# A change to a kernel

A Trainium2 kernel in raw Bass. Each change is traced through the code before it is run; then its result is given, and at the end why.

## The inputs

From the reference program:

~~~python
D_MODEL = 1024
BATCH = 1
SEQ = 1024
DEPTH = 1
PLE_DIM = 256
D_CONF = D_MODEL // 2
D_SC = D_MODEL // 2
N_GROUPS_CONF = 8
N_GROUPS_SC = 8
CONF_KERNEL = 31
SC_KERNEL = 3
FFN_KERNEL = 3
D_FF = 2816
EPS = 1e-6
W_IN_COLS = 2 * D_CONF + 3 * D_SC + 2 * D_MODEL
GRID_W = 64
CTX_LEN = 256
D_MIX = D_MODEL
D_ATTN = D_MIX // 2
D_POOL = D_MIX - D_ATTN
MLA_HEADS = 4
QK_NOPE_DIM = 128
QK_ROPE_DIM = 64
QK_HEAD_DIM = QK_NOPE_DIM + QK_ROPE_DIM
V_HEAD_DIM = D_ATTN // MLA_HEADS
Q_LORA_RANK = 256
KV_LORA_RANK = 128
ROPE_AXIS_DIM = QK_ROPE_DIM // 2
ROPE_BASE = 10000.0
POOL_WINDOWS = (2, 4, 8, 16)
POOL_GROUPS = len(POOL_WINDOWS)
POOL_GROUP_DIM = D_POOL // POOL_GROUPS
Q_BLOCK = 128
NORM_EPS = 1e-6
OFF_CQ = 0
OFF_CKV = OFF_CQ + Q_LORA_RANK
OFF_KR = OFF_CKV + KV_LORA_RANK
OFF_GA = OFF_KR + QK_ROPE_DIM
OFF_PIN = OFF_GA + D_ATTN
OFF_GP = OFF_PIN + D_POOL
D_IN_PROJ = OFF_GP + D_POOL
_drawn_inputs = setup_inputs
def setup_inputs(seed=0):
    out = dict(first_inputs(seed))
    for name, value in second_inputs(seed + 1).items():
        if name != "x":
            out[name + "_2"] = value
    return out
def setup_inputs(seed=0):
    import zlib
    import numpy as np
    out = dict(_drawn_inputs(seed))
    spreads = {}
    factors = {'b_gate': 8.0,
     'conv_a_b': 4.79,
     'ln_a_g': 3.21,
     'ln_a_b': 8.0,
     'conv_f_b': 6.214,
     'g_ple': 7.987,
     'ctx_2': 8.0,
     'c_ctx_2': 8.0,
     'b_mod_2': 5.488,
     'norm_g_2': 3.107,
     'q_lora_g_2': 8.0,
     'w_uq_2': 4.478,
     'kv_lora_g_2': 8.0,
     'q_norm_g_2': 8.0,
     'k_norm_g_2': 8.0,
     'pool_scale_2': 4.412}
    for name, (base, spread) in spreads.items():
        noise = np.random.default_rng([zlib.crc32(name.encode()), seed]).standard_normal(out[name].shape)
        drawn = base * np.exp(spread * noise) if base else spread * noise
        out[name] = __import__('jax').numpy.asarray(drawn.astype(out[name].dtype))
    for name, factor in factors.items():
        out[name] = (out[name] * factor).astype(out[name].dtype)
    return out
~~~

## The kernel

This version passes the check below. Parts that the changes do not touch are left out, as marked.

~~~python
import concourse.bass as bass
from concourse import mybir
from contextlib import ExitStack
F32 = mybir.dt.float32
F32R = mybir.dt.float32r
ALU = mybir.AluOpType
ACT = mybir.ActivationFunctionType
AX = mybir.AxisListType
P = 128
S = 1024
D = 1024
KD = D // P
H = 512
# ... lines 14 to 25 left out
HEADS, NOPE, ROPE, VD = 4, 128, 64, 128
# ... lines 27 to 41 left out
for _b, _bin in enumerate(ROWS):
    _at = _b * P
    for _name, _n in _bin:
        COL[_name] = _at
        _at += _n
SLABS = {}
# ... lines 48 to 54 stand in the diff
_at = 0
# ... lines 56 to 62 stand in the diff
GLU_PAIRS, SHORT_PAIRS = range(0, 3), range(3, 9)
def win_kind(p):
    if p in GLU_PAIRS:
# ... lines 66 to 94 left out
WIN_PRODUCTS = len(WIN_AT)
# ... lines 96 to 98 left out
for _p, _n in enumerate(((0, 2, 0), (5, 3, 0), (5, 3, 0), (5, 3, 2), (2, 3, 2), (4, 3, 0), (4, 3, 2), (2, 3, 2), (4, 3, 0),
                         (5, 4, 0), (5, 4, 0), (5, 4, 0), (5, 4, 0), (5, 4, 0), (5, 3, 0), (4, 2, 0), (0, 0, 0))):
    TAP_ENDS[_p] = (_at, _at + _n[0], _at + _n[0] + _n[1], _at + sum(_n))
    _at += sum(_n)
assert _at == 4 * TAPS_A
GOES_ON = {"kn_pe": ("win_done", WIN_PRODUCTS), "p_scaled": ("win_split", WIN_PRODUCTS), "kn_hi": ("win_hi", WIN_PRODUCTS),
# ... lines 105 to 110 stand in the diff
    def __add__(self, k):
        return Lin(self.c + k, self.n, self.i)
    def val(self, k=0):
        return self.c + k + self.n * self.i if self.n else self.c + k
    def half(self):
        return self.c // 2 + (self.n // 2) * self.i if self.n else self.c // 2
    @property
    def slot(self):
        assert self.n % 2 == 0
        return self.c % 2
# ... lines 121 to 123 left out
def build_program(nc, A, out, ydram, fdram, gdram, sdram):
    KB4 = 4096
    TB = 4160
    def at(name, shape, dtype, offset):
        return nc.alloc_sbuf_tensor_at(name, shape, dtype, offset=offset)
# ... lines 129 to 134 left out
    o_xbl = o_xbh + 8 * KB4
    o_r = o_xbl + 8 * KB4
    o_rbc = o_r + 8 * KB4
    o_c = o_rbc + KB4
    o_t = o_c + 3648
    o_ex = o_t + 4 * TB
    assert o_ex + 3 * KB4 <= nc.sbuf_usable_end
    raw = at("raw", [P, 2, 1024], F32, o_raw)
    whi = at("whi", [P, 2, 1024], F32R, o_whi)
    wlo = at("wlo", [P, 2, 1024], F32R, o_wlo)
    XAh = at("xa_hi", [P, 8, S], F32R, o_xah)
    XAl = at("xa_lo", [P, 8, S], F32R, o_xal)
# ... lines 147 to 149 left out
    ident = at("ident", [P, P], F32, o_c)
# ... lines 151 to 154 left out
    mod_sb = at("mod_sb", [P, 24, 2], F32, o_c + 3200)
    rotm = at("rotm", [ROPE, ROPE], F32, o_c + 3392)
    T = [at(f"t{k}", [P, TB // 4], F32, o_t + k * TB) for k in range(4)]
    rbc = at("rbc", [P, S], F32, o_rbc)
# ... lines 159 to 167 left out
    wraw2 = at("w_in_raw_1", [P, 4, S], F32, o_xal)
    wsum2 = at("w_in_sums", [P, 4, S], F32, o_xah)
# ... lines 170 to 195 left out
    ga = at("silu_gate_a", [P, HEADS, S], F32, o_xal)
# ... lines 197 to 228 left out
    csq = at("cos_sin_q", [P, S], F32, o_xbh + 62464)
    PTh = at("pt_hi", [P, KT, 2 * P], F32R, o_xah)
    rkbc = at("k_scale_bc", [P, NKEY], F32, o_xah + KT * 2 * P * 4)
# ... lines 232 to 239 stand in the diff
    sems = {}
    def sem(name):
        name = GOES_ON[name][0] if name in GOES_ON else name
        if name not in sems:
            sems[name] = nc.alloc_semaphore(name)
        return sems[name]
    def pair(job, a=0, b=1024, p=P):
        return PS[0:p, 1024 * job.slot + a:1024 * job.slot + b]
    def x_pair(job):
        return PS[:, ST + 1024 * job.slot:ST + 1024 * (job.slot + 1)]
    def f32(ap):
        return ap.bitcast(F32)
# ... lines 252 to 260 left out
    pair_free = [sem("pair_free0"), sem("pair_free1")]
    job_done, split_done, slab_begun = sem("job_done"), sem("split_done"), sem("slab_begun")
# ... lines 263 to 281 left out
        elif n in (2, 3, 5):
# ... lines 283 to 326 left out
    S_PLACE, A_PLACE = ((4, H), (0, 0)), ((0, H), (4, 0))
# ... lines 328 to 330 left out
    def gate_in(r):
        at_first = (64 * 9, 64 * 8, stored(16), stored(15))[r % 4]
# ... lines 333 to 338 stand in the diff
        return pair_free[job.slot], job.half() + 1
    def settle(engine):
        engine.wait_ge(sem("consts_in"), 48)
    def sync_program(sp):
        def load(slab, dst_cols, src, first=False):
            if not first:
                sp.wait_ge(split_done, slab.val(-1))
            sp.dma_start(dst_cols, src).then_inc(raw_in[slab.slot], 16)
        def slab8(slab, w, c, first=False):
            load(slab, raw[:, slab.slot, :].rearrange("p (k n) -> p k n", n=P),
                 w[:, ds(c, P)].rearrange("(k p) n -> p k n", p=P), first)
# ... lines 350 to 353 left out
        L = Lin(SLABS["glu"])
        def x_rows(t, n, arrived):
            sp.dma_start(xn[:, t:t + n, :], A["x"][0, t * P:(t + n) * P, :].rearrange("(t p) f -> p t f", p=P)).then_inc(sem(arrived), 16)
        x_rows(0, 1, "load_in0")
        sp.dma_start(gbc[:, :], A["g_mix"][0:1, :].to_broadcast([P, D])).then_inc(sem("consts_in"), 16)
# ... lines 359 to 373 left out
        def win_store(p):
            kind, t = win_kind(p), win_tile(p)
            to = sdram if kind == "b" else gdram
# ... lines 377 to 421 left out
        def x_columns_in(m):
            c0 = H if m >= 4 else 0
# ... lines 424 to 460 left out
        def f_store(src, t):
            sp.wait_ge(sem("f_ready"), t + 1)
            to = fdram[t] if isinstance(t, int) else fdram[ds(t, 1)].rearrange("o p n -> (o p) n")
# ... lines 464 to 514 left out
        def rows_until(j):
            to = mod_rows_at(j // 8, j % 8).stop + 1
# ... lines 517 to 535 left out
        L = Lin(SLABS["mla_in"])
# ... lines 537 to 541 left out
        L = Lin(SLABS["ga"])
# ... lines 543 to 549 left out
        L = Lin(SLABS["pin"])
# ... lines 551 to 559 left out
        def head_slab(h):
# ... lines 561 to 564 left out
            sp.dma_start(q2[:, :, 0:QH],
                         w_q[:, h * QH:(h + 1) * QH].rearrange("(k p) n -> p k n", p=P)).then_inc(sem(f"head_w{h % 2}"), 16)
            pairs = w_q[:, h * QH + NOPE:(h + 1) * QH].rearrange("(k p) (a u j) -> p k a u j", p=P, u=2, j=16)
            for k in range(2):
                swap = q2[:, k, QH:2 * P].rearrange("p (a u j) -> p a u j", u=2, j=16)
                for u in range(2):
                    sp.dma_start(swap[:, :, u, :], pairs[:, k, :, 1 - u, :]).then_inc(sem(f"head_w{h % 2}"), 16)
            if h % 2 == 0:
                sp.dma_start(src[:, 5 * P:7 * P].rearrange("p (g n) -> p g n", n=VD),
                             w_kv[:, h * 2 * P:(h + 2) * 2 * P].rearrange("p (g n) -> p g n", n=2 * P)[:, :, NOPE:NOPE + VD]
                             ).then_inc(sem(f"head_w{h % 2}"), 16)
# ... lines 576 to 578 left out
        sp.dma_start(csq[:, :], A["rope_q"]).then_inc(sem("rope_in"), 16)
        head_slab(2)
        head_slab(3)
# ... lines 582 to 597 stand in the diff
        def split(slab, first=False, lag=0, hi=None, lo=None, n=1024, low=True):
            src = raw[:, slab.slot, 0:n]
            if hi is None:
                hi, lo = whi[:, slab.slot, :], wlo[:, slab.slot, :]
            elif len(hi.shape) == 3:
                src = src.rearrange("p (k n) -> p k n", k=hi.shape[1])
            pool.wait_ge(raw_in[slab.slot], (slab.half() + 1) * 16)
            if not first:
                pool.wait_ge(slab_begun, slab.val(-lag))
            nc.gpsimd.tensor_tensor(small[:, 106 + slab.slot:107 + slab.slot], ones[:, 0:1], ones[:, 0:1], ALU.mult)
            nc.gpsimd.tensor_scalar(hi, src, 1.0, 0.0, ALU.mult, ALU.add).then_inc(sem("split_hi"), 1)
            if not low:
                return
            pool.wait_ge(sem("split_hi"), slab.val(1))
            nc.gpsimd.tensor_tensor(lo, src, f32(hi), ALU.subtract).then_inc(split_done, 1)
# ... lines 613 to 616 left out
        for t in range(5):
            cols = slice(t * P, (t + 1) * P)
            pool.wait_ge(pair_free[t % 2], t // 2 + 1)
# ... lines 620 to 623 left out
        for g in range(WIN_PRODUCTS):
            p, k = WIN_OF[g]
            slot, cols = win_ring(g)
# ... lines 627 to 633 left out
            if k == 5 and p:
                pool.wait_ge(sem("win_sum"), 2 * p + 2)
                pool.wait_ge(sem("win_split"), WIN_AT[p - 1, 3] + 1)
                nc.gpsimd.tensor_tensor(win_sum(p, 3), win_raw(p, 1), win_sum(p, 1), ALU.subtract).then_inc(sem("win_sum3"), 1)
# ... lines 638 to 640 left out
        split(Lin(SLABS["mix_b"] + 1))
        def comb_split(q, u, n):
            g = 7 * u + n
            cols, s = ring(g % 4)
            pool.wait_ge(sem("st_hi"), q * 28 + (g + 1))
            nc.gpsimd.tensor_tensor(wlo[:, s, cols], comb_source(u, n), f32(whi[:, s, cols]), ALU.subtract).then_inc(sem("st_split"), 1)
        def f_low(c):
            hi, lo = f_parts(c)
            for k in (2, 3) if c == 1 else range(4):
                pool.wait_ge(sem("f_hi"), f_base(c) + k + 1)
                nc.gpsimd.tensor_tensor(lo[:, k, :], fraw[FSLOT[c]][:, k, :], f32(hi[:, k, :]), ALU.subtract).then_inc(sem("f_lo"), 1)
# ... lines 652 to 658 stand in the diff
                        for n in range(7):
                            comb_split(q, u, n)
                L = Lin(SLABS["down"])
                pool.wait_ge(sem("st_done"), 4 + 7 * PAIRS - 2)
                split(L)
                pool.wait_ge(sem("st_done"), 4 + 7 * PAIRS)
                split(L + 1)
                for c in range(1, NDC):
                    for k in range(4):
                        split(down_slab_at(c) + k)
# ... lines 669 to 672 left out
            if begin == SLABS["mla_in"] + 2:
                split(Lin(SLABS["mla_in"]))
                split(Lin(SLABS["mla_in"] + 1), low=False)
                pool.wait_ge(split_done, SLABS["mla_in"] + 2)
            if begin == SLABS["pool"]:
                pool.wait_ge(sem("krot_done"), 3)
                for u in range(2):
                    split(Lin(SLABS["w_pool"] + u), hi=wpoolh[:, 2 * u:2 * u + 2, :], lo=wpooll[:, 2 * u:2 * u + 2, :], n=2 * P)
            if begin == SLABS["out"] + 2:
                def head_split(h):
                    L = Lin(SLABS["heads"] + h)
                    n = 7 * P if h % 2 == 0 else 5 * P
                    pool.wait_ge(sem(f"head_w{h % 2}"), 16 * (6 - h % 2) * (h // 2 + 1))
                    split(L, hi=whi[:, L.slot, 0:n], lo=wlo[:, L.slot, 0:n], n=n)
                head_split(0)
                head_split(1)
                for h in range(HEADS):
                    for t in range(8):
                        pool.wait_ge(sem("rs"), 8 * h + t + 1)
# ... lines 692 to 704 stand in the diff
            n = len(dst)
            done = None
            for w, r, f, l in ((whk, rhk, True, False), (whk, rlk, False, False), (wlk, rhk, False, True)):
                for j in range(n):
                    ins = mm(dst[j], w, r[j], start=first and f, stop=last and l)
                    if begun is not None:
                        ins.then_inc(slab_begun, begun)
                        begun = None
                    done = ins
            return done
        def gemm(job, slab, rh, rl, kts, wcol, new_slab=True, n=1024, each_k=None, waited=KD, order=None,
                 col0=0, p=P, begins=1, weights=None, between=None, read=None):
            if job.n or job.c >= 2:
                pe.wait_ge(pair_free[job.slot], job.half())
            if new_slab:
                pe.wait_ge(split_done, slab.val(1))
            cuts = [(a, min(a + H, n)) for a in range(0, n, H)]
            order = order or range(kts)
            for n_k, k in enumerate(order):
                if between is not None:
                    between(n_k)
                if each_k is not None and k < waited:
                    pe.wait_ge(each_k[0], each_k[1] + (k + 1))
                if weights is None:
                    w = slice(wcol(k), wcol(k) + P)
                    wh, wl = whi[0:p, slab.slot, w], wlo[0:p, slab.slot, w]
                else:
                    wh, wl = (x[0:p, wcol(k)[0], wcol(k)[1]] for x in weights)
                last = split_products(
                    [pair(job, a, b) for a, b in cuts], wh, wl,
                    [rh[0:p, k, col0 + a:col0 + b] for a, b in cuts],
                    [rl[0:p, k, col0 + a:col0 + b] for a, b in cuts],
                    k == order[0], k == order[-1], begins if new_slab and k == order[0] else None)
                if read is not None and k == read[0]:
                    last.then_inc(read[1], 1)
            last.then_inc(job_done, 1)
        def warm(n, bank=6):
            for _ in range(n):
                mm(PS[:, H * bank:H * (bank + 1)].rearrange("p (t n) -> p t n", n=P), ones[:, :],
                   ident[:, :].unsqueeze(1).to_broadcast([P, 4, P]), start=True, stop=True)
        def w8(k):
# ... lines 746 to 809 left out
        def win_product(p, k):
            g = WIN_AT[p, k]
            slot, cols = win_ring(g)
# ... lines 813 to 841 left out
                pe.wait_ge(sem("ln_v"), 3)
# ... lines 843 to 889 left out
                column_sums(T[1], 8, 0, sem("ln_v"), 10)
# ... lines 891 to 898 left out
                branch_first_product(J, L, A_PLACE, lambda c, k: (sem("branch_hi"), 2 * k + c + 1),
                                     lambda c, k: (sem("branch_lo"), k + 1))
# ... lines 901 to 906 left out
                pe.wait_ge(sem("xt_sb"), m)
            for t in range(8):
                last = nc.tensor.transpose(PS[:, ST + t * P:ST + (t + 1) * P], xcol(m, t), ident[:, :])
            last.then_inc(sem("xt_pe"), 1)
# ... lines 911 to 913 left out
        def ffn_down(c, between=None):
# ... lines 915 to 934 left out
        J, L = Lin(JOBS["ffn"]), Lin(SLABS["ffn"])
# ... lines 936 to 941 left out
        gemm(J, L, XBh, XBl, KD, w8, each_k=(sem("fx_lo"), 0), between=up_sums)
# ... lines 943 to 981 left out
        J, L = Lin(JOBS["down0"]), Lin(SLABS["down"])
# ... lines 983 to 1003 left out
        J, L = Lin(JOBS["ple"]), Lin(SLABS["ple"])
        gemm(J, L, XBh, XBl, KD, w8, each_k=(sem("fx_lo"), 8), between=end_sums)
# ... lines 1006 to 1036 left out
        J, L = Lin(JOBS["mla_in"]), Lin(SLABS["mla_in"])
# ... lines 1038 to 1046 left out
        gemm(J, L, hch, hcl, KD, w8, n=CTX, begins=None, between=entry_steps)
# ... lines 1048 to 1084 left out
        j, L = Lin(JOBS["ga"]), Lin(SLABS["ga"])
        gemm(j, L, XBh, XBl, KD, w8, between=key_sums)
# ... lines 1087 to 1094 left out
        J, L = Lin(JOBS["pin"]), Lin(SLABS["pin"])
        for gq in range(4):
            gemm(J + gq, L + gq, XBh, XBl, KD, w8, begins=3 if gq == 2 else 1)
        J, L = Lin(JOBS["pool"]), Lin(SLABS["pool"])
        for n, gq in enumerate(GROUPS):
            gemm(J + 2 * n, L + n, XBh, XBl, KD, w8)
            pe.wait_ge(sem("branch2_lo"), n + 1)
# ... lines 1102 to 1146 left out
        PT_CHUNKS = ((0, 0, 4), (0, 4, 8), (0, 8, 10), (1, 0, 4), (1, 4, 8), (1, 8, 10))
        def turn(g, j):
            a, k0, k1 = PT_CHUNKS[j]
            pe.wait_ge(sem("p_scaled"), GOES_ON["p_scaled"][1] + 4 * g + 2 * a + (1 if k0 == 0 else 2))
            if 6 * g + j >= 2:
                pe.wait_ge(sem("pt_lo"), 6 * g + j - 1)
            for k in range(k0, k1):
                o = H * (5 + j % 2) + (k - k0) * P
                last = nc.tensor.transpose(PS[:, o:o + P], Pr[a][:, k * P:(k + 1) * P], ident[:, :])
            last.then_inc(sem("pt_pe"), 1)
        def scores(g, a, k0, k1, sums=None):
# ... lines 1158 to 1173 left out
        def pv(g, at_col=SC):
            h = g // 4
            pe.wait_ge(sem("v_lo"), 5 * (h // 2 + 1))
            if g >= 1:
                pe.wait_ge(sem("o_read"), g)
            o = PS[:, at_col:at_col + 2 * P]
            v = slice(VD * (h % 2), VD * (h % 2 + 1))
            for k in range(KT):
                if k % 4 == 0:
                    pe.wait_ge(sem("pt_lo"), 6 * g + 4 + k // 4)
                mm(o, Vh[:, k, v], PTh[:, k, :], start=k == 0, stop=False)
                mm(o, Vh[:, k, v], PTl[:, k, :], start=False, stop=False)
                last = mm(o, Vl[:, k, v], PTh[:, k, :], start=False, stop=k == KT - 1)
            last.then_inc(sem("pv_done"), 1)
# ... lines 1188 to 1190 left out
        for h in range(HEADS):
# ... lines 1192 to 1195 left out
                pe.wait_ge(sem("s_read"), 8 * h)
# ... lines 1197 to 1212 left out
                pe.wait_ge(sem("o_read"), before)
# ... lines 1214 to 1218 left out
                query_product(h, c, 0, 0, 4 * c).then_inc(sem("nope_pe"), 1)
# ... lines 1220 to 1230 left out
                        pe.wait_ge(sem("o_read"), 4 * h)
# ... lines 1232 to 1252 left out
                pe.wait_ge(sem("pt_lo"), 6 * g)
                pe.wait_ge(sem("o_read"), g)
# ... lines 1255 to 1259 left out
            pe.wait_ge(sem("q_fold"), GOES_ON["q_fold"][1] + 2 * h + 2)
# ... lines 1261 to 1263 left out
            for g in range(4 * h + 1, 4 * h + 4):
                pe.wait_ge(sem("s_read"), 2 * g - 1)
# ... lines 1266 to 1269 left out
                if g == 4 * h + 1:
                    turn(g - 1, 0)
                turn(g - 1, 1)
                pe.wait_ge(sem("s_read"), 2 * g)
                scores(g, 0, 1024, 1280)
                turn(g - 1, 2)
                scores(g, 1, 0, 256).then_inc(sem("s_done"), 1)
                turn(g - 1, 3)
                scores(g, 1, 256, 768)
                turn(g - 1, 4)
                scores(g, 1, 768, 1280).then_inc(sem("s_done"), 1)
                turn(g - 1, 5)
# ... lines 1282 to 1311 stand in the diff
    var, sd, rcp = small[:, 0:16], small[:, 16:32], small[:, 32:48]
    ssq, c_ss = small[:, 48:56], small[:, 56:58]
# ... lines 1314 to 1320 left out
    def scalar_program(act):
        fn = nc.scalar.activation
# ... lines 1323 to 1325 left out
        act.dma_start(ident[:, :], A["ident"]).then_inc(sem("consts_in"), 16)
        act.dma_start(rotm[:, :], A["rotate"]).then_inc(sem("consts_in"), 16)
# ... lines 1328 to 1377 left out
        def win_hi(g):
# ... lines 1379 to 1381 left out
            slot, cols = win_ring(g)
# ... lines 1383 to 1395 left out
        def win_copy(p, n):
            k, to = ((1, pc[p % 2][:, 0:H]), (6, pc[p % 2][:, H:S]), (7, pd[p % 2][:, H:S]))[n]
# ... lines 1398 to 1416 left out
        def short_hi(c):
            k0, c0 = S_PLACE[c]
# ... lines 1419 to 1423 left out
        J = Lin(JOBS["glu"])
# ... lines 1425 to 1470 left out
            act.wait_ge(sem("ln_v"), 4 + i)
            if i >= 2:
                act.wait_ge(sem("ln_v"), 8)
            fn(T[2 + i % 2][:, 0:S], conv[:, i, :], ACT.Square).then_inc(sem("ln_sq"), 1)
# ... lines 1475 to 1478 left out
            act.wait_ge(sem("ln_n"), i + 1)
            fn(conv[:, i, :], conv[:, i, :], ACT.Silu, scale=col("ln_a_g", i), bias=col("ln_a_b", i)).then_inc(sem("a_silu"), 1)
            act.wait_ge(sem("a_silu"), i + 1)
# ... lines 1482 to 1484 left out
                fn(XBh[:, k0 + i, c0:c0 + H], conv[:, i, H * c:H * (c + 1)], ACT.Copy).then_inc(sem("branch_hi"), 1)
# ... lines 1486 to 1490 left out
            fn(XAh[:, m, :], mixf[:, m, :], ACT.Copy).then_inc(sem("mx_hi"), 1)
# ... lines 1492 to 1495 left out
                act.wait_ge(sem("xt_pe"), q * 2 + (u + 1))
                act.wait_ge(sem("x2_ready"), q * 2 + (u + 1))
                fn(T[0][:, 0:S], PS[:, ST:ST + S], ACT.Copy).then_inc(sem("xt_sb"), 1)
# ... lines 1499 to 1629 left out
        J = Lin(JOBS["mla_in"])
# ... lines 1631 to 1694 left out
        def turned_hi(g, j):
            a, k0, k1 = ((0, 0, 4), (0, 4, 8), (0, 8, 10), (1, 0, 4), (1, 4, 8), (1, 8, 10))[j]
# ... lines 1697 to 1707 left out
        for h in range(HEADS):
# ... lines 1709 to 1725 left out
            act.wait_ge(sem("nope_pe"), 2 * h + 1)
# ... lines 1727 to 1735 left out
            act.wait_ge(sem("nope_pe"), 2 * h + 2)
# ... lines 1737 to 1748 left out
            for j, (k0, k1) in enumerate(((0, 4), (4, 8), (8, 10))):
                act.wait_ge(sem("kbc"), 3 * h + j + 1)
                if h and j == 0:
                    act.wait_ge(sem("s_read"), 8 * h)
                o = H * (5 + j % 2)
                fn(rkbc[:, k0 * P:k1 * P], PS[:, o:o + (k1 - k0) * P], ACT.Copy).then_inc(sem("kbc_read"), 1)
# ... lines 1755 to 1765 left out
        for j in range(6):
            turned_hi(15, j)
# ... lines 1768 to 1778 stand in the diff
        steps = [0]
        def link(ins):
# ... lines 1781 to 1787 left out
        def rstd(n, width, cols, count, roots, dg=None, dcount=None, at_col=0, to=None, src=None):
            dve.wait_ge(sem("cols_pe"), cols)
            ts(var[:, 0:n], PS[:, SC + at_col:SC + at_col + n] if src is None else src, 1.0 / width, EPS, ALU.mult, ALU.add).then_inc(sem("var"), 1)
            dve.wait_ge(sem("sd"), count)
            to = rcp[:, 0:n] if to is None else to
# ... lines 1793 to 1829 left out
        def taps_of(a, b):
            for n in range(a, b):
                i, k = divmod(n, TAPS_A)
                source = gpad[:, i, k:k + S]
# ... lines 1834 to 1855 left out
        def token_sub(n):
            to, a, b = (((0, 0), (0, H), (0, 0)), ((0, H), (4, H), (0, H)), ((4, H), (4, H), (0, 0)), ((4, 0), (4, 0), (4, H)))[n]
# ... lines 1858 to 1861 left out
        def token_low2(n):
            k0, c0 = ((0, 0), (0, H), (4, H), (4, 0))[n]
# ... lines 1864 to 1866 left out
        def win_sums(p, which):
            if p >= NWP:
                return
            a11, a12, a21, a22 = (win_raw(p, r) for r in range(4))
            s1, s2, s3, s4 = (win_sum(p, r) for r in range(4))
# ... lines 1872 to 1907 left out
                    dve.wait_ge(sem("short_tap"), 2 * i + k - 1)
                stt(T[2 + i % 2][:, 0:S], T[1][:, k:k + S], col("conv_b_w", i + 4 * k), T[2 + i % 2][:, 0:S],
                    ALU.mult, ALU.add).then_inc(sem("short_tap"), 1)
# ... lines 1911 to 1915 left out
        J = Lin(JOBS["glu"])
# ... lines 1917 to 1932 left out
            ins.then_inc(sem("ln_v"), 1)
# ... lines 1934 to 1964 left out
                dve.wait_ge(sem("short_tap"), 2 * t)
# ... lines 1966 to 1971 left out
                dve.wait_ge(sem("short_tap"), 2 * t + 4)
# ... lines 1973 to 1979 left out
                dve.wait_ge(sem("ln_v"), v[0])
# ... lines 1981 to 1998 left out
            dve.wait_ge(sem("mx_hi"), m + 1)
            tt(XAl[:, m, :], mixf[:, m, :], f32(XAh[:, m, :]), ALU.subtract).then_inc(sem("mx_lo"), 1)
        mix_b(0)
        dve.wait_ge(sem("ln_sq"), 2)
# ... lines 2003 to 2005 left out
            dve.wait_ge(sem("ln_sq"), 1 + i)
            dve.wait_ge(sem("ln_v"), v[0])
# ... lines 2008 to 2014 left out
                tt(conv[:, i, :], conv[:, i, :], T[1][:, 0:S], ALU.mult).then_inc(sem("ln_n"), 1)
# ... lines 2016 to 2020 left out
                    dve.wait_ge(sem("branch_hi"), 2 * (i - 2) + c + 1)
                    ins = tt(XBl[:, k0 + i - 2, c0:c0 + H], conv[:, i - 2, H * c:H * (c + 1)], f32(XBh[:, k0 + i - 2, c0:c0 + H]),
                             ALU.subtract)
                ins.then_inc(sem("branch_lo"), 1)
# ... lines 2025 to 2043 left out
                dve.wait_ge(sem("xt_sb"), q * 2 + (u + 1))
# ... lines 2045 to 2310 left out
        J = Lin(JOBS["mla_in"])
# ... lines 2312 to 2347 left out
                dve.wait_ge(sem("branch2_lo"), at_n)
# ... lines 2349 to 2355 left out
            tt(XAl[:, 4 + gq, :], pl[:, :], f32(XAh[:, 4 + gq, :]), ALU.subtract).then_inc(sem("branch2_lo"), 1)
# ... lines 2357 to 2359 left out
            tt(XAl[:, 4 + gq, :], pl[:, :], f32(XAh[:, 4 + gq, :]), ALU.subtract).then_inc(sem("branch2_lo"), 1)
# ... lines 2361 to 2364 left out
            dve.wait_ge(sem("branch2_lo"), 4 + at_n)
# ... lines 2366 to 2371 left out
        def turned_lo(g, j):
            a, k0, k1 = ((0, 0, 4), (0, 4, 8), (0, 8, 10), (1, 0, 4), (1, 4, 8), (1, 8, 10))[j]
            dve.wait_ge(sem("pt_hi_"), 6 * g + j + 1)
            o = H * (5 + j % 2)
            cols = slice(P * a, P * (a + 1))
            tt(PTl[:, k0:k1, cols], PS[:, o:o + (k1 - k0) * P].rearrange("p (t n) -> p t n", n=P),
               f32(PTh[:, k0:k1, cols]), ALU.subtract).then_inc(sem("pt_lo"), 1)
# ... lines 2379 to 2385 left out
                                           accum_out=mx[:, a:a + 1]).then_inc(sem("s_read"), 1)
            dve.wait_ge(sem("s_read"), 2 * g + a + 1)
# ... lines 2388 to 2392 left out
        def gated(g):
            h, p = g // 4, g % 4
            dve.wait_ge(sem("pv_done"), g + 1)
            part = ga[:, h, :].rearrange("p (q t) -> p t q", t=8)[:, 2 * p:2 * p + 2, :]
            o = 4 * H if p == 3 and h < HEADS - 1 else SC
            tt(part, PS[:, o:o + 2 * P].rearrange("p (t q) -> p t q", t=2), part, ALU.mult).then_inc(sem("o_read"), 1)
        for h in range(HEADS):
# ... lines 2400 to 2466 left out
            stt(rqs, tmp8, SCALE, rql, ALU.mult, ALU.mult).then_inc(sem("qf"), 1)
# ... lines 2468 to 2484 left out
                    gated(g - 1)
        inverse(15, 1)
# ... lines 2487 to 2504 stand in the diff
            sync_program(sp)
        @block.gpsimd
        def _(pool):
            pool_program(pool, SLABS["end"])
# ... lines 2509 to 2529 left out
    for half in (0, 32):
# ... lines 2531 to 2543 left out
def kernel(**inputs):
# ... lines 2545 to 2548 left out
    arrays, A = {}, {}
    for name, a in [(n, inputs[n]) for n in _NAMES] + list(shape_constants().items()):
        a = np.ascontiguousarray(a)
        arrays[f"in_{name}"] = a
        A[name] = nc.dram_tensor(f"in_{name}", a.shape, mybir.dt.from_np(a.dtype), kind="ExternalInput").ap()
    out = nc.dram_tensor("out_x", (1, S, D), F32, kind="ExternalOutput").ap()
    ydram = nc.dram_tensor("y_scratch", (8, P, S), F32, kind="Internal").ap()
    fdram = nc.dram_tensor("f_scratch", (NF, P, S), F32, kind="Internal").ap()
    gdram = nc.dram_tensor("gate_scratch", (2 * KD, P, S), F32, kind="Internal").ap()
    sdram = nc.dram_tensor("short_scratch", (KC, P, S), F32, kind="Internal").ap()
# ... lines 2559 to 2561 left out
~~~

## The check

Each version is built for the chip and then run in the instruction-level simulator with its race detector on. The run must end, and the outputs must be finite and agree with the reference within bounds. A version can fail by a data race, a semaphore race, a deadlock, NaN or inf, wrong values, a read of memory that it has not written, or a refusal by the build. The simulator fills memory that was never written with NaN and refuses most reads of bytes that still belong to an earlier tile.

## Change 1, to the kernel above

~~~diff
--- before.py
+++ after.py
@@ -48,7 +48,7 @@
 _at = 0
 for _name, _n in (("glu", 2), ("mix_b", KD // 2), ("mix_a", KD // 2), ("wo", KD),
                   ("ffn", 4), ("down", 4 * (NDC - 1) + 2), ("ple", KD), ("mla_in", 4), ("ga", 4),
-                  ("pin", 4), ("w_pool", 2), ("pool", 4), ("heads", HEADS), ("out", KD), ("end", 0)):
+                  ("pin", 4), ("w_pool", 2), ("pool", 4), ("heads", HEADS), ("out", 2), ("end", 0)):
     SLABS[_name] = _at
     _at += _n
 JOBS = {}
@@ -56,7 +56,7 @@
 for _name, _n in (("x", 8), ("glu", 2), ("mix_b", KD), ("mix_a", KD), ("wo", KD),
                   ("ffn", 4), ("down0", 16), ("ctx", 2), ("p", 2), ("down", 8 * (NDC - 3)), ("ffn_end", 8),
                   ("ple", 2 * KD + 2), ("mla_in", 6), ("ga", 4), ("pin", 4), ("pool", 8), ("heads", 0),
-                  ("out", KD), ("end", 0)):
+                  ("out", 2), ("end", 0)):
     JOBS[_name] = _at
     _at += _n
 NWP = 17
@@ -105,6 +105,12 @@
            "kn_sq": ("win_copy", 3 * NWP), "kn_lo": ("win_add", 3 * NWP), "qn_lo": ("win_sum", 2 * NWP), "q_fold": ("win_sum3", 2 * NWP),
            "qr_sq": ("h_raw", 5), "qr_f": ("tok_dve", 10), "qr_hi": ("tok_hi", 6), "y_in": ("win_raw0", 64 * 9 + 64),
            "y_out": ("win_raw1", 64 * 8 + 64), "out_done0": ("pair_out0", 32 * 5 + 64), "out_done1": ("pair_out1", 32 * 5 + 64)}
+OUT_PAIRS, OUT_ORDER = 3, (1, 2, 6, 5, 7, 4, 3)
+OUT_BANKS = ({1: 6, 2: 7, 5: 0}, {1: 1, 2: 2, 5: 3}, {1: 6, 2: 7, 5: 0})
+OUT_TILES = (0, 1) + tuple(2 + n for n in range(2 * OUT_PAIRS - 2)) + (7, 6)
+GOES_ON.update({"ot_raw": ("mx_hi", 8), "ot_sub": ("mx_lo", 8), "ot_hi": ("branch_hi", 8), "ot_lo": ("branch_lo", 4),
+                "ow_sum": ("ln_v", 10), "ow_hi": ("ln_sq", 4), "ow_lo": ("ln_n", 4), "o_done": ("a_silu", 4),
+                "o_copy": ("xt_pe", 8), "o_add": ("xt_sb", 8), "o_out": ("short_tap", 8)})
 class Lin:
     def __init__(self, c, n=0, i=0):
         self.c, self.n, self.i = c, n, i
@@ -232,8 +238,12 @@
     PTl = at("pt_lo", [P, KT, 2 * P], F32R, o_t)
     Pr = [at(f"prob{k}", [P, NKEY], F32, o_t + KT * 2 * P * 4 + 5120 * k) for k in range(2)]
     ybuf = at("y_back", [P, 8, S], F32, o_xbh)
-    yout = at("out_t", [P, 2, S], F32, o_xbl)
-    onat = at("out_nat", [P, 2, 8, P], F32, o_xbl + 2 * KB4)
+    yout = at("out_t", [P, 2, S], F32, o_t)
+    onat = at("out_nat", [P, 2, 8, P], F32, o_t + 2 * KB4)
+    otr = at("out_token_raw", [P, 8, S], F32, o_r)
+    otl = at("out_token_lo", [P, 8, S], F32R, o_r)
+    oth = at("out_token_hi", [P, 8, S], F32R, o_xbl)
+    oc = [at(f"out_copies_{k}", [P, 3, H], F32, o_ex + 3 * H * 4 * k) for k in range(2)]
     PS = nc.alloc_psum_tensor("ps", [P, 4096], F32)
     ST, SC, MODB = 2048, 3584, 3072
     conv_ps = PS[:, 6 * H:8 * H]
@@ -333,6 +343,21 @@
         return sem(("win_raw0", "win_raw1", "pair_out0", "pair_out1")[r % 4]), at_first + 16 * (r // 4 + 1)
     def gate_ring(r):
         return (pc[1], pd[1], pc[0], pd[0])[r % 4]
+    def on(name, n):
+        return sem(name), GOES_ON[name][1] + n
+    def out_of(g):
+        return g // 7, OUT_ORDER[g % 7]
+    def out_ring(g):
+        return g % 2, slice(H * (1, 1, 0, 0)[g % 4], H * ((1, 1, 0, 0)[g % 4] + 1))
+    def out_raw(q, r):
+        return raw[:, r // 2, H * (r % 2):H * (r % 2 + 1)] if q % 2 == 0 else wraw2[:, r, H:S]
+    def out_sum(q, r):
+        return wsum2[:, r, H:S] if q else (rbc[:, 0:H], rbc[:, H:S], oc[1][:, 0, :], oc[1][:, 1, :])[r]
+    def out_source(q, k):
+        return out_raw(q, {1: 0, 2: 1, 4: 3}[k]) if k in (1, 2, 4) else out_sum(q, {5: 0, 6: 1, 7: 2, 3: 3}[k])
+    def out_bank(q, k):
+        b = OUT_BANKS[q][{6: 1, 7: 1, 4: 1, 3: 5}.get(k, k)]
+        return PS[:, H * b:H * (b + 1)]
     def ring(n):
         return slice(H * (n % 2), H * (n % 2 + 1)), n // 2
     def free(job):
@@ -582,16 +607,30 @@
         L = Lin(SLABS["out"])
         slab8(L, A["w_out_2"][0], 0)
         slab8(L + 1, A["w_out_2"][0], P)
+        sp.wait_ge(split_done, SLABS["out"] + 2)
+        for r in range(4):
+            c = (2 + r // 2) * P
+            sp.dma_start(out_raw(0, r).rearrange("p (k n) -> p k n", n=P),
+                         A["w_out_2"][0][H * (r % 2):H * (r % 2 + 1), c:c + P].rearrange("(k p) n -> p k n", p=P)
+                         ).then_inc(sem("head_w0"), 16)
         sp.wait_ge(sem("y_out"), GOES_ON["y_out"][1] + 8 * 16)
         sp.wait_ge(sem("pv_done"), 4 * HEADS)
         for m in range(8):
             sp.dma_start(ybuf[:, m, :], ydram[m]).then_inc(sem("y_in"), 16)
-        for m in range(2, 8):
-            slab8(L + m, A["w_out_2"][0], m * P)
-        for m in range(8):
-            sp.wait_ge(sem("on_ready"), m + 1)
+        def out_weights(q):
+            for r in range(4):
+                c = (2 + 2 * q + r // 2) * P
+                sp.dma_start(out_raw(q, r).rearrange("p (k n) -> p k n", n=P),
+                             A["w_out_2"][0][H * (r % 2):H * (r % 2 + 1), c:c + P].rearrange("(k p) n -> p k n", p=P)
+                             ).then_inc(sem(f"head_w{q % 2}"), 16)
+        sp.wait_ge(job_done, JOBS["out"] + 2)
+        out_weights(1)
+        sp.wait_ge(*on("ow_lo", 7))
+        out_weights(2)
+        for u, m in enumerate(OUT_TILES):
+            sp.wait_ge(sem("on_ready"), u + 1)
             sp.dma_start(out[0, :, m * P:(m + 1) * P].rearrange("(t p) f -> p t f", p=P),
-                         onat[:, m % 2, :, :]).then_inc(sem(f"out_done{m % 2}"), 16)
+                         onat[:, u % 2, :, :]).then_inc(sem(f"out_done{u % 2}"), 16)
         for k in range(2):
             sp.wait_ge(sem(f"out_done{k}"), GOES_ON["out_done0"][1] + 4 * 16)
     def pool_program(pool, n_slabs):
@@ -652,7 +691,7 @@
         for begin, end, lag in ((SLABS["mix_b"] + 2, SLABS["ffn"] + 4, 0), (SLABS["ple"], SLABS["mla_in"], 0),
                                 (SLABS["mla_in"] + 2, SLABS["w_pool"], 0),
                                 (SLABS["pool"], SLABS["heads"], 0),
-                                (SLABS["out"] + 2, n_slabs, 0)):
+                                (SLABS["out"] + 2, SLABS["out"] + 2, 0)):
             if begin == SLABS["ple"]:
                 with pool.Fori(0, PAIRS // 4) as q:
                     for u in range(4):
@@ -692,13 +731,23 @@
                         for k in (slice(0, H), slice(H, NKEY)):
                             nc.gpsimd.tensor_scalar(Pr[t % 2][:, k], Pr[t % 2][:, k], rsum4[:, t % 4:t % 4 + 1], 0.0,
                                                     ALU.mult, ALU.add).then_inc(sem("p_scaled"), 1)
+                        if h == HEADS - 1 and t % 2 == 1:
+                            j = 4 + t // 2
+                            pool.wait_ge(sem("nope_pe"), 2 * HEADS)
+                            nc.gpsimd.tensor_tensor(otr[:, j, :], f32(XAh[:, j, :]), f32(XAl[:, j, :]), ALU.add).then_inc(sem("ot_raw"), 1)
                     if h < 2:
                         head_split(h + 2)
                     else:
                         split(Lin(SLABS["out"] + h - 2))
-            with pool.Fori(begin // 2, end // 2) as q:
-                split(Lin(0, 2, q))
-                split(Lin(1, 2, q), lag=lag)
+                for g in range(7 * OUT_PAIRS):
+                    slot, cols = out_ring(g)
+                    pool.wait_ge(*on("ow_hi", g + 1))
+                    nc.gpsimd.tensor_tensor(wlo[:, slot, cols], out_source(*out_of(g)), f32(whi[:, slot, cols]),
+                                            ALU.subtract).then_inc(sem("ow_lo"), 1)
+            else:
+                with pool.Fori(begin // 2, end // 2) as q:
+                    split(Lin(0, 2, q))
+                    split(Lin(1, 2, q), lag=lag)
     def tensor_program(pe):
         mm = nc.tensor.matmul
         def split_products(dst, whk, wlk, rhk, rlk, first, last, begun=None):
@@ -1282,30 +1331,81 @@
                 if g == 4 * h + 1:
                     pe.wait_ge(sem("qf"), 4 * h + 1)
                 pv(g - 1)
-        def end_turns(n):
-            if n == 0:
-                pe.wait_ge(sem("s_read"), 8 * HEADS)
-                turn(15, 0)
-                turn(15, 1)
-            elif n < 4:
-                turn(15, n + 1)
-            elif n == 4:
-                turn(15, 5)
-                pv(15)
-                warm(3, 4)
         J, L = Lin(JOBS["out"]), Lin(SLABS["out"])
-        for m in range(9):
-            if m < 8:
-                gemm(J + m, L + m, XAh, XAl, KD, w8, each_k=(sem("branch2_lo"), 8) if m == 0 else None, waited=4,
-                     order=(4, 5, 6, 7, 0, 1, 2, 3), between=end_turns if m == 0 else None)
-            if m >= 1:
-                u = m - 1
-                pe.wait_ge(sem("yo_ready"), u + 1)
-                if u >= 1:
-                    pe.wait_ge(sem("on_ready"), u)
-                for t in range(8):
-                    last = nc.tensor.transpose(PS[:, ST + t * P:ST + (t + 1) * P], yout[:, u % 2, t * P:(t + 1) * P], ident[:, :])
-                last.then_inc(sem("yt_pe"), 1)
+        def first_tiles(m, k):
+            job, s = J + m, (L + m).slot
+            w = slice(k * P, (k + 1) * P)
+            return split_products([pair(job, 0, H), pair(job, H, S)], whi[:, s, w], wlo[:, s, w],
+                                  [XAh[:, k, 0:H], XAh[:, k, H:S]], [XAl[:, k, 0:H], XAl[:, k, H:S]], k == 4, k == 3)
+        def out_transposes(u):
+            if u:
+                pe.wait_ge(sem("on_ready"), u)
+            for t in range(8):
+                last = nc.tensor.transpose(PS[:, ST + t * P:ST + (t + 1) * P], yout[:, u % 2 if u < 6 else 7 - u, t * P:(t + 1) * P],
+                                           ident[:, :])
+            last.then_inc(sem("yt_pe"), 1)
+        def out_product(q, k):
+            g, o = 7 * q + OUT_ORDER.index(k), out_bank(q, k)
+            slot, cols = out_ring(g)
+            pe.wait_ge(*on("ow_lo", g + 1))
+            if q == 0 and k in (6, 5, 7, 4):
+                pe.wait_ge(*on("ot_lo", {6: 1, 5: 2, 7: 3, 4: 4}[k]))
+            if k in (6, 7, 4):
+                pe.wait_ge(*on("o_copy", 3 * q + {6: 1, 7: 2, 4: 3}[k]))
+            if k == 3:
+                pe.wait_ge(*on("o_add", 3 * q + 2))
+            if (q, k) == (0, 1):
+                pe.wait_ge(sem("pt_lo"), 6 * 4 * HEADS)
+            if (q, k) == (0, 2):
+                pe.wait_ge(sem("o_read"), 4 * HEADS)
+            if (q, k) in ((0, 5), (1, 1)):
+                pe.wait_ge(pair_free[0], (J + 2).half())
+            if (q, k) == (1, 2):
+                pe.wait_ge(pair_free[1], (J + 3).half())
+            if q == 2 and k in (1, 2, 5):
+                pe.wait_ge(*{1: on("o_out", 3), 2: on("o_add", 1), 5: on("o_add", 3)}[k])
+            (bh, bl), k0, c0 = {1: ((XAh, XAl), 0, 0), 2: ((XAh, XAl), 4, 0), 3: ((XAh, XAl), 4, H), 5: ((oth, otl), 0, 0),
+                                7: ((oth, otl), 0, H), 6: ((oth, otl), 4, H), 4: ((oth, otl), 4, 0)}[k]
+            for j in range(4):
+                w = slice(cols.start + j * P, cols.start + (j + 1) * P)
+                for i, (wp, bp) in enumerate(((whi, bh), (whi, bl), (wlo, bh))):
+                    last = mm(o, wp[:, slot, w], bp[:, k0 + j, c0:c0 + H], start=k in (1, 2, 5) and j == 0 and i == 0,
+                              stop=j == 3 and i == 2, skip_group_check=True)
+            last.then_inc(sem("o_done"), 1)
+        pe.wait_ge(pair_free[0], J.half())
+        pe.wait_ge(pair_free[1], (J + 1).half())
+        pe.wait_ge(split_done, (L + 1).val(1))
+        pe.wait_ge(sem("s_read"), 8 * HEADS)
+        turn(15, 0)
+        turn(15, 1)
+        for n in range(4):
+            last = first_tiles(0, 4 + n)
+            if n < 3:
+                turn(15, n + 2)
+        last.then_inc(sem("o_done"), 1)
+        turn(15, 5)
+        pv(15)
+        for n in range(4):
+            last = first_tiles(1, 4 + n)
+        last.then_inc(sem("o_done"), 1)
+        for m in range(2):
+            for k in range(4):
+                pe.wait_ge(sem("branch2_lo"), 8 + k + 1)
+                last = first_tiles(m, k)
+            last.then_inc(job_done, 1)
+        for q in range(OUT_PAIRS):
+            for k in OUT_ORDER:
+                out_product(q, k)
+                if k in (7, 4):
+                    u = 2 * q + (0 if k == 7 else 1)
+                    if q == 0:
+                        pe.wait_ge(sem("yo_ready"), u + 1)
+                    else:
+                        pe.wait_ge(*on("o_out", 4 * q - (0 if k == 7 else 1)))
+                    out_transposes(u)
+        for u in (6, 7):
+            pe.wait_ge(*on("o_out", 4 * OUT_PAIRS - (7 - u)))
+            out_transposes(u)
     def one(f):
         return f[0], 1
     cqs = at("sq_cq", [P, 2, S], F32, o_xah + 4 * KB4)
@@ -1768,11 +1868,59 @@
         act.wait_ge(sem("o_read"), 4 * HEADS)
         for h in range(HEADS):
             fn(XAh[:, h, :], ga[:, h, :], ACT.Copy).then_inc(sem("branch2_hi"), 1)
-        for m in range(8):
-            act.wait_ge(sem("yt_pe"), m + 1)
-            if m >= 2:
-                act.wait_ge(sem(f"out_done{m % 2}"), GOES_ON["out_done0"][1] + 16 * (m // 2))
-            fn(onat[:, m % 2, :, :].rearrange("p t n -> p (t n)"), PS[:, ST:ST + S], ACT.Copy).then_inc(sem("on_ready"), 1)
+        def token_hi3(n):
+            k0, c0 = ((0, 0), (0, H), (4, H), (4, 0))[n]
+            act.wait_ge(*on("ot_sub", n + 1))
+            fn(oth[:, k0:k0 + 4, c0:c0 + H], otr[:, k0:k0 + 4, c0:c0 + H], ACT.Copy).then_inc(sem("ot_hi"), 1)
+        def out_hi(g):
+            if g >= 7 * OUT_PAIRS:
+                return
+            q, k = out_of(g)
+            slot, cols = out_ring(g)
+            if g < 2:
+                act.wait_ge(*on("o_done", g + 1))
+            elif g < 4:
+                act.wait_ge(job_done, JOBS["out"] + g - 1)
+            else:
+                act.wait_ge(*on("o_done", g - 1))
+            if k in (1, 2, 4):
+                act.wait_ge(sem(f"head_w{q % 2}"), (192, 160)[q % 2] + 64 * (q // 2 + 1))
+            else:
+                act.wait_ge(*on("ow_sum", 4 * q + {5: 1, 6: 2, 7: 3, 3: 4}[k]))
+            fn(whi[:, slot, cols], out_source(q, k), ACT.Copy).then_inc(sem("ow_hi"), 1)
+        def out_copy(q, n):
+            k = (1, 6, 7)[n]
+            act.wait_ge(*on("o_done", 3 + 7 * q + OUT_ORDER.index(k)))
+            fn(oc[q % 2][:, n, :], out_bank(q, k), ACT.Copy).then_inc(sem("o_copy"), 1)
+        def out_natural(u):
+            act.wait_ge(sem("yt_pe"), u + 1)
+            if u >= 2:
+                act.wait_ge(sem(f"out_done{u % 2}"), GOES_ON["out_done0"][1] + 16 * (u // 2))
+            fn(onat[:, u % 2, :, :].rearrange("p t n -> p (t n)"), PS[:, ST:ST + S], ACT.Copy).then_inc(sem("on_ready"), 1)
+        out_hi(0)
+        token_hi3(0)
+        token_hi3(1)
+        out_hi(1)
+        token_hi3(2)
+        token_hi3(3)
+        out_hi(2)
+        out_hi(3)
+        for q in range(OUT_PAIRS):
+            g = 7 * q
+            out_copy(q, 0)
+            out_hi(g + 4)
+            out_hi(g + 5)
+            out_copy(q, 1)
+            out_hi(g + 6)
+            out_hi(g + 7)
+            out_copy(q, 2)
+            out_hi(g + 8)
+            out_natural(2 * q)
+            out_hi(g + 9)
+            out_natural(2 * q + 1)
+            out_hi(g + 10)
+        out_natural(6)
+        out_natural(7)
     def vector_program(dve):
         tt, ts, stt = nc.vector.tensor_tensor, nc.vector.tensor_scalar, nc.vector.scalar_tensor_tensor
         marks = [0]
@@ -2487,18 +2635,84 @@
         for j in range(6):
             turned_lo(15, j)
         gated(15)
+        def token_sub3(n):
+            to, x, y = (((0, 0), (0, H), (0, 0)), ((0, H), (4, H), (0, H)), ((4, H), (4, H), (0, 0)), ((4, 0), (4, 0), (4, H)))[n]
+            o = otr[:, to[0]:to[0] + 4, to[1]:to[1] + H]
+            a = (otr if x[0] else ga)[:, x[0]:x[0] + 4, x[1]:x[1] + H]
+            b = (ga if n < 2 else otr)[:, y[0]:y[0] + 4, y[1]:y[1] + H]
+            if n >= 2:
+                dve.wait_ge(*on("ot_sub", n))
+            tt(o, a, b, ALU.subtract).then_inc(sem("ot_sub"), 1)
+        def token_low3(n):
+            k0, c0 = ((0, 0), (0, H), (4, H), (4, 0))[n]
+            dve.wait_ge(*on("ot_hi", n + 1))
+            tt(otl[:, k0:k0 + 4, c0:c0 + H], otr[:, k0:k0 + 4, c0:c0 + H], f32(oth[:, k0:k0 + 4, c0:c0 + H]),
+               ALU.subtract).then_inc(sem("ot_lo"), 1)
+        def out_sums(q):
+            a11, a12, a21, a22 = (out_raw(q, r) for r in range(4))
+            s1, s2, s3, s4 = (out_sum(q, r) for r in range(4))
+            dve.wait_ge(sem(f"head_w{q % 2}"), (192, 160)[q % 2] + 64 * (q // 2 + 1))
+            if q > 1:
+                dve.wait_ge(*on("ow_lo", 7 * q))
+            tt(s1, a21, a22, ALU.add).then_inc(sem("ow_sum"), 1)
+            dve.wait_ge(*on("ow_sum", 4 * q + 1))
+            tt(s2, s1, a11, ALU.subtract).then_inc(sem("ow_sum"), 1)
+            tt(s3, a11, a21, ALU.subtract).then_inc(sem("ow_sum"), 1)
+            dve.wait_ge(*on("ow_sum", 4 * q + 2))
+            tt(s4, a12, s2, ALU.subtract).then_inc(sem("ow_sum"), 1)
+        def out_add(q, n):
+            k, c = ((2, 0), (5, 2), (3, 1))[n]
+            if n == 1:
+                dve.wait_ge(*on("o_copy", 3 * q + 3))
+            else:
+                dve.wait_ge(*on("o_done", 3 + 7 * q + OUT_ORDER.index(k)))
+                dve.wait_ge(*on("o_copy", 3 * q + c + 1))
+            tt(oc[q % 2][:, c, :], out_bank(q, k), oc[q % 2][:, c, :], ALU.add).then_inc(sem("o_add"), 1)
+        def out_part(q, n):
+            u, part, of, add = ((0, 0, 0, 1), (1, H, 2, 2), (1, 0, None, 0), (0, H, 1, 3))[n]
+            m = 2 + 2 * q + u
+            if add:
+                dve.wait_ge(*on("o_add", 3 * q + add))
+            else:
+                dve.wait_ge(*on("o_done", 3 + 7 * q + OUT_ORDER.index(4)))
+            if n < 2:
+                dve.wait_ge(sem("yt_pe"), 2 * q + n + 1)
+            source = out_bank(q, 4) if of is None else oc[q % 2][:, of, :]
+            stt(yout[:, u, part:part + H], source, mod_sb[:, 16 + m, 0:1], ybuf[:, m, part:part + H],
+                ALU.mult, ALU.add).then_inc(sem("o_out"), 1)
+        dve.wait_ge(sem("o_read"), 4 * HEADS)
+        token_sub3(0)
+        dve.wait_ge(*on("ot_raw", 4))
+        token_sub3(1)
         for h in range(HEADS):
             dve.wait_ge(sem("branch2_hi"), 8 + h + 1)
+            dve.wait_ge(*on("ot_sub", 2))
             tt(XAl[:, h, :], ga[:, h, :], f32(XAh[:, h, :]), ALU.subtract).then_inc(sem("branch2_lo"), 1)
-        for m in range(8):
+        token_sub3(2)
+        token_sub3(3)
+        out_sums(0)
+        token_low3(2)
+        token_low3(0)
+        dve.wait_ge(sem("y_in"), GOES_ON["y_in"][1] + 8 * 16)
+        def first_out(m):
             J = Lin(JOBS["out"] + m)
             dve.wait_ge(job_done, J.val(1))
-            if m == 0:
-                dve.wait_ge(sem("y_in"), GOES_ON["y_in"][1] + 8 * 16)
-            if m >= 2:
-                dve.wait_ge(sem("yt_pe"), m - 1)
             stt(yout[:, m % 2, :], pair(J), mod_sb[:, 16 + m, 0:1], ybuf[:, m, :], ALU.mult, ALU.add).then_inc(sem("yo_ready"), 1)
             after_all(*one(free(J)))
+        first_out(0)
+        token_low3(1)
+        token_low3(3)
+        first_out(1)
+        for q in range(OUT_PAIRS):
+            out_add(q, 0)
+            if q + 1 < OUT_PAIRS:
+                out_sums(q + 1)
+            out_part(q, 0)
+            out_add(q, 1)
+            out_part(q, 1)
+            out_part(q, 2)
+            out_add(q, 2)
+            out_part(q, 3)
     with nc.Block() as block:
         @block.sync
         def _(sp):
~~~

### Trace

1. Hunks in order.
- SLABS/JOBS: "out" becomes 2 slabs and 2 jobs.
- Constants: OUT_PAIRS, OUT_ORDER, OUT_BANKS and OUT_TILES; GOES_ON gains eleven names that continue old semaphores.
- Buffers: `yout` and `onat` move to o_t; `otr`/`otl` at o_r, `oth` at o_xbl, `oc` at o_ex.
- Helpers: ring, raw, sum and bank maps.
- sync: raw loads on head_w0/head_w1, then stores in OUT_TILES order.
- Pool: `ot_raw` sums in head 3, 21 low parts, no Fori for "out".
- PE: first tiles, 21 products, transposes.
- ACT: token highs, weight highs, copies, natural copies.
- DVE: token differences and lows, weight sums, adds, parts.

2. Is the algebra right? The weight blocks are a11, a12 (tile c, two row halves) and a21, a22 (tile c+1). S1=a21+a22, S2=S1-a11, S3=a11-a21, S4=a12-S2. `token_sub3` gives T1=B12-B11, T3=B22-B12, T2=B22-T1, and B21-T2 last. Bank of product 1 collects P1, +P6 (U2), +P7 (U3), +a22(B21-T2) = C21. P1+P2 = C11, P5+U3 = C22, P5+P3+U2 = C12. `out_part` puts C11 at (0, 0), C22 at (1, H), C21 at (1, 0), C12 at (0, H). These are Winograd's formulas with the fourth sign folded in.

3. Token differences in place. `ga` and XAl share o_xal. Can XAl overwrite `ga` early? Subs 0 and 1 alone read `ga`, and the XAl write has `dve.wait_ge(*on("ot_sub", 2))` as well as branch2_hi, which covers the ACT read. Sub 1 needs B22 from Pool: `on("ot_raw", 4)`. Sub 2 waits ot_sub 2, sub 3 waits 3. Lows run in order 2, 0, 1, 3, so ot_lo reaches 1 for T2, 2 for T1, 3 for T3, 4 for the last; PE waits `{6: 1, 5: 2, 7: 3, 4: 4}`. Each low waits ot_hi n+1, with highs in order 0..3, so overwriting otr follows its ACT read.

4. What did Pool overwrite at otr rows 4..7 in head 3? At t=1, 3, 5, 7 it writes o_r+16 KiB onward. The layout lines there are left out. The write follows rs of head 3 and `nope_pe` 8, so the query products feeding those scores are over; a K or V operand there cannot be excluded from the printed lines, but none is shown. Rows 0..3 are written by DVE after o_read 16; `csq` reaches 1024 bytes into o_r, and its use for queries has ended by then.

5. whi ring. g=0 takes slot 0, columns H:S; first tile 0 read those for k=4..7, closed by o_done 1. g=1 takes slot 1, o_done 2. g=2 takes slot 0, 0:H, job_done out+1; g=3 out+2. g=4 waits o_done 3: two first-tile increments plus product 0. g=13 waits 12, product 9; g=20 waits 19, product 16. Pool's wlo write waits ow_hi, which inherits this, and each product waits ow_lo, so the ACT overwrite also follows Pool's read.

6. DMA counts. Old totals are 16·6·2=192 and 16·5·2=160; new waits are 256, 224 and 320, each a full sum. The raw reload for q=0 follows split_done out+2. For q=2 it follows ow_lo 7, which needs ow_sum 4 and every high of q=0. For q=1 it lands in XAl rows 0..3, H:S, after job_done out+2; no later product reads XA's B12. q=1 sums go to XAh's same quarter after `first_out(1)`; q=2 sums wait ow_lo 14.

7. PSUM. q=0 uses banks 6, 7, 0. Turns use 5 and 6: product 1 waits pt_lo 96. Bank 7 held pv(15): product 2 waits o_read 16. Bank 0 waits pair_free0. q=1 uses 1, 2, 3, guarded by pair_free0 and pair_free1. q=2 returns to 6 (o_out 3, the C21 read), 7 (o_add 1), 0 (o_add 3). Within q, P6, P7, P4 wait o_copy 1, 2, 3 and P3 waits o_add 2. Does `out_add(q, 1)` see P5? It waits copy 3, which follows P7, and the Trainium skill says matmuls complete in program order. Only the first matmul of 1, 2, 5 has start, so has_written survives the later accumulations. No reader shares a bank with a live write. GpSimd touches only SBUF.

8. Could the engines lock? q=0: PE does 1, 2, 6, 5, 7, then transposes u=0 on yo_ready 1. DVE gave that before `out_add(0,0)`. ACT reaches out_hi(8), needing product 4, already issued before the transpose, and ow_sum 5..7, from out_sums(1), whose loads follow job_done. `out_part(0,0)` waits yt_pe 1, then add 1 frees P3. ACT's natural copy 0 precedes out_hi(9), so transpose u=1 gets on_ready 1. q=1: DVE waits ow_lo 14, requiring out_hi(13) and product 9; product 9 needs only o_copy 4, ow_lo 10. sp issues out_weights(2) after ow_lo 7 and before any store, and natural copies 0 and 1 need no store. Last: u=6 waits o_out 11, slot 1, tile 7; u=7 waits 12, slot 0, tile 6. OUT_TILES ends 7, 6. It drains.

9. Buffers. oc[1] slices 0 and 1 hold q=0 sums; copies of q=1 start after product 7, whose ow_lo 8 follows all q=0 reads. oc[0] for q=2: slice 1 is read by o_out 4, which transposes u=2 waited for. oc ends at o_ex+12288, exactly 3·KB4. yout (o_t to +8192) overlaps PTl, but job_done follows pv(15). onat is written only after yt_pe. Yout reuse waits yt_pe 2q+1 and 2q+2.

10. Continued semaphores. mx_hi 8, mx_lo 8, branch_hi 8, branch_lo 4, ln_sq 4, ln_n 4, a_silu 4, xt 8, and short_tap 8 (two taps times four) fit the printed loops. ln_v 10 matches the last column_sums wait; its full tally lies in omitted lines. slab_begun loses increments, but Pool's remaining splits wait only for earlier slabs.

11. No fault follows from the printed lines. The riskiest access is Pool's early write of otr rows 4..7, ordered by `pool.wait_ge(sem("nope_pe"), 2 * HEADS)`; the residue is hidden layout and the ln_v total. The forecast is that the version passes.

Verdict before the run: it passes the check (chance of passing: 77 in 100).

### Result

The version deadlocked.

~~~text
DeadlockException: Deadlock detected!
simulate(): machine quiescent with 36 timeline(s) still parked — deadlock:
  core 0 I-12016: parked on SemWait { wait: SyncWait { sync_type: semaphore, id: 105, ant_name: Some("split_done"), wait_mode: sem_ge_imm, wait_value: Some(76), wait_reg: None }, receive_overhead_ns: 12 }
  core 0 I-15259: parked on SemWait { wait: SyncWait { sync_type: semaphore, id: 228, ant_name: Some("pt_hi_"), wait_mode: sem_ge_imm, wait_value: Some(91), wait_reg: None }, receive_overhead_ns: 7 }
  core 0 I-1759: parked on SemWait { wait: SyncWait { sync_type: semaphore, id: 106, ant_name: Some("slab_begun"), wait_mode: sem_ge_imm, wait_value: Some(75), wait_reg: None }, receive_overhead_ns: 35 }
[cut]
~~~

## Trying a fix

The cut message shows waits for `split_done` 76, `pt_hi_` 91 and `slab_begun` 75. If "out" starts at slab 74, as these values imply, `split(Lin(SLABS["out"] + 1))` waits for `slab_begun` 75, the increment with which `gemm` began slab 74. `first_tiles` passes no `begun`, and PE waits for `(L + 1).val(1)`, 76, before any tile: Pool waits for PE and PE for Pool. `turn(15, 0)` stands behind that wait, so ACT never raises `pt_hi_` to 91 = 6 * 15 + 1. Step 10 missed that slab 75 waits for its predecessor's start. This repair restores the increment and moves the 76 wait behind it; either alone still locks. This keeps Pool's original guard on slot 1, which a larger `lag` would weaken.

~~~diff
--- before.py
+++ after.py
@@ -1333,9 +1333,9 @@
                 pv(g - 1)
         J, L = Lin(JOBS["out"]), Lin(SLABS["out"])
-        def first_tiles(m, k):
+        def first_tiles(m, k, begun=None):
             job, s = J + m, (L + m).slot
             w = slice(k * P, (k + 1) * P)
             return split_products([pair(job, 0, H), pair(job, H, S)], whi[:, s, w], wlo[:, s, w],
-                                  [XAh[:, k, 0:H], XAh[:, k, H:S]], [XAl[:, k, 0:H], XAl[:, k, H:S]], k == 4, k == 3)
+                                  [XAh[:, k, 0:H], XAh[:, k, H:S]], [XAl[:, k, 0:H], XAl[:, k, H:S]], k == 4, k == 3, begun)
         def out_transposes(u):
             if u:
@@ -1375,10 +1375,10 @@
         pe.wait_ge(pair_free[0], J.half())
         pe.wait_ge(pair_free[1], (J + 1).half())
-        pe.wait_ge(split_done, (L + 1).val(1))
+        pe.wait_ge(split_done, L.val(1))
         pe.wait_ge(sem("s_read"), 8 * HEADS)
         turn(15, 0)
         turn(15, 1)
         for n in range(4):
-            last = first_tiles(0, 4 + n)
+            last = first_tiles(0, 4 + n, 1 if n == 0 else None)
             if n < 3:
                 turn(15, n + 2)
@@ -1386,4 +1386,5 @@
         turn(15, 5)
         pv(15)
+        pe.wait_ge(split_done, (L + 1).val(1))
         for n in range(4):
             last = first_tiles(1, 4 + n)
~~~

Slab 74 is split after head 2, so PE can take it, turn group 15 and raise `slab_begun` to 75 at the first product of tile 0. Pool then splits slab 75, and tile 1 finds 76. The head weights are read before that increment. No buffer or other count changes. The main risk is a second fault that the deadlock hid, above all the early `otr` writes over a left-out layout or the continued count of `ln_v`. Chance of passing: 73 in 100.

The patched version passed the check.

The run confirms that the restored increment and the moved wait together end the deadlock; neither was run alone, and the patched version was not run on a chip. This cures the fault and keeps the whole change. It gives up only that Pool's split of slab 75 cannot start before tile 0's first product. `lag=1` on that split would probably serve as well, with its order left to the `rs` and `nope_pe` waits; it was not run, and the lines in which PE reads the last head's weights in slot 1 are left out.

## Why change 1 failed

The rule comes from the code: a `wait_ge` needs enough increments that can be reached without passing the wait itself. Before the change, `gemm` supplied one through its default `begins=1`, and its first tile waited only for its own slab's split. The next slab's wait came after that tile. A chip would hang too; the Trainium skill's hang page lists unsatisfiable semaphore waits as a cause.

The trace in hindsight. Step 10 went wrong: "slab_begun loses increments, but Pool's remaining splits wait only for earlier slabs." It noticed the lost increment and then dismissed it without putting a number on the wait. At h = 3 the count asked for includes the beginning of slab out itself, which is one of the lost increments.

Step 8 is the other gap. It tested for a lock only from the first product onward. The four waits ahead of `turn(15, 0)` were never walked. Asking what Pool needs before it can finish slab out+1 would have led back to the tiles behind those waits. "It drains" was therefore unsupported. The step also gives `out_hi(8)` a wait on `ow_sum` that it does not have: g = 8 is product 2, which waits only for `head_w1` among the sources, and the sums of q = 1 are first needed by `out_hi(9)`. That slip does not bear on the deadlock.

The recounts of the ring, DMA and bank values in steps 5 to 7 agree with the code, and the patched version leaves them as they were. Step 11's forecast fell with step 10.

To carry over. When a change replaces a helper call that also increments a handshake semaphore, list each remaining wait on that semaphore with its value and find the new increment. Where a wait is hoisted above work, check that its producer does not need that work.
